# A change to a kernel

A Trainium2 kernel in raw Bass. Each change is traced through the code before it is run; then its result is given, and at the end why.

## The inputs

From the reference program:

~~~python
D_MODEL = 1024
BATCH = 1
SEQ = 1024
DEPTH = 1
DEC_BATCH = 8
DEC_SEQ = 1
PAST_LEN = 2048
PAGE_SIZE = 128
ATT_HEADS = 16
ATT_KV_HEADS = 4
ATT_HEAD_DIM = 64
ATT_GROUP = ATT_HEADS // ATT_KV_HEADS
ATT_WIDTH = ATT_HEADS * ATT_HEAD_DIM
KV_WIDTH = ATT_KV_HEADS * ATT_HEAD_DIM
WINDOW = 128
ATT_BLOCK = WINDOW
N_BUCKETS = 32
MAX_DISTANCE = 128
SSD_HEADS = 16
SSD_HEAD_DIM = 64
SSD_WIDTH = SSD_HEADS * SSD_HEAD_DIM
SSD_GROUPS = 2
SSD_HPG = SSD_HEADS // SSD_GROUPS
D_STATE = 128
CONV_WIDTH = 4
CONV_DIM = SSD_WIDTH + 2 * SSD_GROUPS * D_STATE
SSD_CHUNK = 128
MIX_WIDTH = ATT_WIDTH + SSD_WIDTH
IN_SPLITS = (ATT_WIDTH, KV_WIDTH, KV_WIDTH, SSD_WIDTH, CONV_DIM, SSD_HEADS)
IN_COLS = sum(IN_SPLITS)
N_MEM = 256
MEM_HEADS = 4
MEM_HEAD_DIM = D_MODEL // MEM_HEADS
PEER_HEADS = 8
N_KEYS = 128
N_EXPERTS = N_KEYS * N_KEYS
PEER_TOPK = 16
PEER_QDIM = 256
PEER_HALF = PEER_QDIM // 2
PEER_BLOCK = 128
EPS = 1e-6
kernel_name = 'hymba_swa_ssd_peer_memory_step'
~~~

## The kernel

This version passes the check below. Parts that the changes do not touch are left out, as marked.

~~~python
from contextlib import ExitStack
import numpy as np
import concourse.bass as bass
from concourse import mybir
F32 = mybir.dt.float32
U32 = mybir.dt.uint32
ALU = mybir.AluOpType
ACT = mybir.ActivationFunctionType
AX = mybir.AxisListType
P = 128
D = 1024
DB = D // P
SEQ = 1024
TILES = SEQ // P
DEC = 8
# ... lines 16 to 29 left out
MEM_HEADS, MEM_HD = 4, 256
PEER_HEADS, N_KEYS, TOPK = 8, 128, 16
SLOTS = PEER_HEADS * TOPK
EPS = 1e-6
FAR = -1e30
BANK = 512
class Event:
    def __init__(self, sem, per=1, unit=1):
        self.sem, self.per, self.unit = sem, per, unit
# ... lines 39 to 82 left out
def attention_prompt(nc, io, psum, shared, w_qkv, w_zx):
    ident, bias, sinks, gain = shared["ident"], shared["bias"], shared["sinks"], shared["gain_mix"]
    with Stage(nc) as stage:
        sb, sem, event = stage.buffer, stage.semaphore, stage.event
        x = sb("att_x", [P, D])
        junk = sb("att_junk", [P, D])
        ms = sb("att_ms", [P, 1])
        rstd = sb("att_rstd", [P, 1])
        half = sb("att_half", [P, 1])
# ... lines 92 to 102 left out
        top = sb("att_top", [P, HEADS])
# ... lines 104 to 127 left out
        ms_ready = event("att_ms_ready")
        rstd_ready = event("att_rstd_ready")
# ... lines 130 to 146 left out
        out_ready = event("att_out_ready")
        stored = event("att_stored", 1, 16)
# ... lines 149 to 164 left out
        def _(sp):
# ... lines 166 to 176 left out
                sp.dma_start(io["rstd"][rows, :], rstd[:]).then_inc(rstd_stored.sem, 16)
# ... lines 178 to 186 left out
            for c in range(3):
                cols = slice(c * BANK, (c + 1) * BANK)
# ... lines 189 to 576 left out
def attention_sample(nc, io, psum, shared, w_qkv, w_zx, own_zx):
    ident, sink, gain = shared["ident"], shared["sink_col"], shared["gain_mix"]
    KEYS = WINDOW + 1
    with Stage(nc) as stage:
        sb, sem = stage.buffer, stage.semaphore
        x = sb("sat_x", [DEC, D])
        junk = sb("sat_junk", [DEC, D])
        ms = sb("sat_ms", [DEC, 1])
        rstd = sb("sat_rstd", [DEC, 1])
        half = sb("sat_half", [DEC, 1])
# ... lines 587 to 596 left out
        top = sb("sat_top", [HEADS, DEC])
# ... lines 598 to 606 left out
        x_turned, ms_ready, rstd_ready = sem("sat_x_turned"), sem("sat_ms_ready"), sem("sat_rstd_ready")
# ... lines 608 to 612 left out
        oms_ready, orstd_ready, out_ready = sem("sat_oms_ready"), sem("sat_orstd_ready"), sem("sat_out_ready")
        stored = sem("sat_stored")
# ... lines 615 to 641 left out
        def _(pe):
            def project_zx(i):
                cols, bank = zx_cols(i), zx_chunks[i][1]
# ... lines 645 to 695 left out
        def _(act):
            def take_zx(i):
                cols, bank = zx_cols(i), zx_chunks[i][1]
# ... lines 699 to 703 left out
            act.wait_ge(rstd_ready, 1)
# ... lines 705 to 718 left out
            nc.scalar.activation(junk[:], o[:], ACT.Square, accum_out=ms[:]).then_inc(oms_ready, 1)
# ... lines 720 to 723 left out
        def _(pool):
            nc.gpsimd.memset(half[:], -0.5)
            for root, ready, done in ((rstd, ms_ready, rstd_ready), (orstd, oms_ready, orstd_ready)):
# ... lines 727 to 729 left out
                nc.gpsimd.tensor_tensor(root[:], ms[:], half[:], ALU.pow).then_inc(done, 1)
        @block.vector
        def _(dve):
            nc.vector.memset(q_heads[:], 0.0)
            dve.wait_ge(x_turned, 1)
            nc.vector.tensor_tensor(hT[:], psum[0][:, 0:DB * DEC].rearrange("p (b t) -> p b t", b=DB),
                                    gain[:, :, None].broadcast_to([P, DB, DEC]), ALU.mult).then_inc(hT_ready, 1)
            dve.wait_ge(rstd_ready, 1)
            dve.wait_ge(projected, 3)
            nc.vector.tensor_scalar(kv[:], psum[3][0:DEC, :], rstd[:], None, ALU.mult).then_inc(kv_ready, 1)
# ... lines 740 to 791 left out
            nc.vector.tensor_scalar(o[:], o[:], orstd[:], None, ALU.mult).then_inc(out_ready, 1)
def ssd_prompt(nc, io, psum, shared, w_zx, own_zx):
    ident, tri, ones, conv = (shared[k] for k in ("ident", "tri", "ones", "conv"))
    NH = SSD_HEADS
    with Stage(nc) as stage:
        sb, sem, event = stage.buffer, stage.semaphore, stage.event
        junk = sb("ssd_junk", [P, D])
        rstd, yms, yrstd = (sb("ssd_" + n, [P, 1]) for n in ("rstd", "yms", "yrstd"))
        half, part = sb("ssd_half", [P, 1]), sb("ssd_part", [P, 1])
# ... lines 801 to 856 left out
        y_gated, out_ready = event("ssd_y_gated"), event("ssd_out_ready")
        state_ready = event("ssd_state_ready")
        stored = event("ssd_stored", 1, 16)
# ... lines 860 to 885 left out
        def _(sp):
# ... lines 887 to 890 left out
            def store(t):
                sp.wait_ge(out_ready.sem, out_ready.this(t))
                sp.dma_start(io["mixed"][bass.ds(t * P, P), D:2 * D], out_rows[:]).then_inc(stored.sem, 16)
# ... lines 894 to 924 left out
            sp.wait_ge(stored.sem, stored.this(TILES - 1))
# ... lines 926 to 1043 left out
        def _(act):
# ... lines 1045 to 1109 left out
            def load_rstd(u):
                act.dma_start(rstd[:], io["rstd"][bass.ds(u * P, P), :]).then_inc(rstd_in.sem, 16)
# ... lines 1112 to 1188 left out
        def _(dve):
# ... lines 1190 to 1206 left out
            def scaled(t):
                dve.wait_ge(stored.sem, stored.last(t))
# ... lines 1209 to 1211 left out
                dve.sem_inc(out_ready.sem, 1)
# ... lines 1213 to 1217 left out
            def middle(u):
                dve.wait_ge(rstd_in.sem, rstd_in.this(u))
                for name, at in (("x0", 0), ("x2", 2)):
                    src, free = full(name, u)
                    nc.vector.tensor_scalar(xbc[:, at * BANK:(at + 1) * BANK], src[:], rstd[:], None, ALU.mult).then_inc(free, 1)
# ... lines 1223 to 1225 left out
                nc.vector.scalar_tensor_tensor(dt_raw[:], src[:, 0:NH], rstd[:], dt_bias[:], ALU.mult, ALU.add).then_inc(free, 1)
# ... lines 1227 to 1256 left out
            def finish(t):
                for g in range(SSD_G):
                    src, free = full(f"yd{g}", t)
                    cols = slice(g * BANK, (g + 1) * BANK)
                    nc.vector.tensor_tensor(y[:, cols], y[:, cols], src[:], ALU.add).then_inc(free, 1)
# ... lines 1262 to 1270 left out
                for g in range(SSD_G):
                    src, free = full(f"st{g}", t)
                    cols = slice(g * BANK, (g + 1) * BANK)
                    nc.vector.tensor_tensor(state[:, cols], state[:, cols], src[:], ALU.add).then_inc(free, 1)
# ... lines 1275 to 1360 left out
def memory_kv_and_sample_step(nc, io, psum, shared, mkT, mv, w_out, w_mo, own_x, mixed_rows, w_out_in, rows_in, own_in):
    ident, gain = shared["ident"], shared["gain_mem"]
    MT = N_MEM // P
    NH = SSD_HEADS
    with Stage(nc) as stage:
        sb, sem = stage.buffer, stage.semaphore
        w_mk, w_mv = w_mo, sb("w_mv", [P, DB, D])
        x, junk = sb("mem_x", [P, MT, D]), sb("mem_junk", [P, D])
        hT = sb("mem_hT", [P, MT, DB, P])
        mk = sb("mem_k", [P, MT, D])
        ms, rstd, half = sb("mem_ms", [P, MT]), sb("mem_rstd", [P, MT]), sb("mem_half", [P, MT])
        x_in, wk_in, wv_in = sem("mem_x_in"), sem("mem_wk_in"), sem("mem_wv_in")
        turned, hT_ready, ms_ready, rstd_ready = sem("mem_turned"), sem("mem_hT_ready"), sem("mem_ms_ready"), sem("mem_rstd_ready")
        projected, k_ready, v_ready, k_turned, stored = (sem("mem_" + n) for n in ("projected", "k_ready", "v_ready", "k_turned", "stored"))
# ... lines 1375 to 1382 left out
        state_stored, pairs_stored, y_in, gated, yms_ready, yrstd_ready, out_ready, out_stored = (
            sem("step_" + n) for n in ("state_stored", "pairs_stored", "y_in", "gated", "yms_ready", "yrstd_ready", "out_ready", "out_stored"))
# ... lines 1385 to 1388 left out
        def _(sp):
# ... lines 1390 to 1409 left out
            sp.dma_start(io["p_mem_k"].rearrange("(m p) n -> p m n", p=P), mk[:]).then_inc(stored, 16)
# ... lines 1411 to 1419 left out
            sp.wait_ge(out_ready, 1)
            sp.dma_start(io["mixed"][SEQ:TOKENS, D:2 * D], y[:]).then_inc(out_stored, 16)
            sp.wait_ge(stored, 16)
# ... lines 1423 to 1449 left out
        def _(act):
# ... lines 1451 to 1454 left out
            act.sem_inc(ms_ready, 1)
# ... lines 1456 to 1459 left out
            act.wait_ge(rstd_ready, 1)
# ... lines 1461 to 1466 left out
            for m in range(MT):
                if m == 1:
                    act.wait_ge(gated, 1)
                    nc.scalar.activation(junk[0:DEC, :], y[:], ACT.Square, accum_out=yms[:]).then_inc(yms_ready, 1)
# ... lines 1471 to 1476 left out
        def _(pool):
            nc.gpsimd.memset(half[:], -0.5)
            for src, dst, ready, done, n in ((ms, rstd, ms_ready, rstd_ready, P), (yms, yrstd, yms_ready, yrstd_ready, DEC)):
# ... lines 1480 to 1482 left out
                nc.gpsimd.tensor_tensor(dst[:], src[:], half[0:n, 0:src.shape[-1]], ALU.pow).then_inc(done, 1)
        @block.vector
        def _(dve):
            for m in range(MT):
                for h in range(2):
                    dve.wait_ge(turned, 2 * m + h + 1)
                    nc.vector.tensor_tensor(hT[:, m, 4 * h:4 * h + 4, :], psum[2 * m + h][:].rearrange("p (b t) -> p b t", b=4),
                                            gain[:, 4 * h:4 * h + 4, None].broadcast_to([P, 4, P]), ALU.mult).then_inc(hT_ready, 1)
# ... lines 1491 to 1514 left out
            nc.vector.tensor_scalar(y[:], y[:], yrstd[:], None, ALU.mult).then_inc(out_ready, 1)
# ... lines 1516 to 1520 left out
def memory_read(nc, io, psum, shared, w_out, w_mq, w_mo, mkT, mv, mixed, w_out_in, rows_in, own_in):
    ident = shared["ident"]
    READ = 2
    with Stage(nc) as stage:
        sb, sem, event = stage.buffer, stage.semaphore, stage.event
        x = sb("read_x", [P, D])
        mT = sb("read_mT", [P, 2 * DB, P])
        x1, x2 = sb("read_x1", [P, D]), sb("read_x2", [P, D])
# ... lines 1529 to 1532 left out
        ms, rstd, scale = sb("read_ms", [P, 1]), sb("read_rstd", [P, 1]), sb("read_scale", [P, 1])
        ms2, rstd2 = sb("read_ms2", [P, 1]), sb("read_rstd2", [P, 1])
        half, part = sb("read_half", [P, 1]), sb("read_part", [P, 1])
        top, total = sb("read_top", [P, MEM_HEADS]), sb("read_total", [P, MEM_HEADS])
        xn, gain_ffn = sb("read_xn", [P, D]), sb("read_gain_ffn", [P, D])
# ... lines 1538 to 1551 left out
        ms_ready, rstd_ready = event("read_ms_ready"), event("read_rstd_ready")
# ... lines 1553 to 1555 left out
        x2_ready, stored = event("read_x2_ready"), event("read_stored", 1, 16)
        ms2_ready, rstd2_ready = event("read_ms2_ready"), event("read_rstd2_ready")
        xn_ready, xn_stored = event("read_xn_ready"), event("read_xn_stored", 1, 16)
        gain_in = sem("read_gain_in")
        block = stage.block()
        @block.sync
        def _(sp):
# ... lines 1563 to 1570 left out
            def store_x2(t):
                sp.wait_ge(x2_ready.sem, x2_ready.this(t))
                sp.dma_start(io["x2"][rows(t), :], x2[:]).then_inc(stored.sem, 16)
            def store_xn(t):
                sp.wait_ge(xn_ready.sem, xn_ready.this(t))
# ... lines 1576 to 1583 left out
            sp.dma_start(gain_ffn[:], io["norm_ffn_w"].broadcast_to([P, D])).then_inc(gain_in, 16)
# ... lines 1585 to 1593 left out
            sp.wait_ge(stored.sem, stored.this(READ - 1))
# ... lines 1595 to 1701 left out
        def _(act):
# ... lines 1703 to 1712 left out
            def turn(t):
# ... lines 1714 to 1716 left out
                act.sem_inc(ms_ready.sem, 1)
# ... lines 1718 to 1739 left out
        def _(pool):
# ... lines 1741 to 1743 left out
            pool.sem_inc(rstd_ready.sem, 1)
# ... lines 1745 to 1756 left out
        def _(dve):
# ... lines 1758 to 1761 left out
            def with_gain(dst, gain, prefix, first, t, n):
                for h in range(n):
                    src, free = full(f"{prefix}{first + h}", t)
                    nc.vector.tensor_tensor(dst[:, 4 * h:4 * h + 4, :], src[:].rearrange("p (b t) -> p b t", b=4),
                                            gain[:, 4 * h:4 * h + 4, None].broadcast_to([P, 4, P]), ALU.mult).then_inc(free, 1)
# ... lines 1767 to 1772 left out
            def ffn_rows(t):
                if t == 0:
                    dve.wait_ge(gain_in, 16)
# ... lines 1776 to 1779 left out
                dve.sem_inc(xn_ready.sem, 1)
            def turn(t, u, first=False):
                dve.wait_ge(x_in.sem, x_in.this(t))
                for c in range(2):
                    src, free = full(f"r{c}", t)
                    cols = slice(c * BANK, (c + 1) * BANK)
                    nc.vector.tensor_tensor(x1[:, cols], src[:], x[:, cols], ALU.add).then_inc(free, 1)
# ... lines 1787 to 1796 left out
                dve.wait_ge(rstd_ready.sem, rstd_ready.this(t))
# ... lines 1798 to 1815 left out
                dve.wait_ge(stored.sem, stored.last(t))
                for c in range(2):
                    src, free = full(f"y{c}", t)
                    cols = slice(c * BANK, (c + 1) * BANK)
                    nc.vector.tensor_tensor(x2[:, cols], src[:], x1[:, cols], ALU.add).then_inc(free, 1)
# ... lines 1821 to 1828 left out
def memory_read_sample(nc, io, psum, shared, w_out, w_mq, w_mo, x1, mixed, own_in):
    ident = shared["ident"]
    ROWS = DEC * MEM_HEADS
    with Stage(nc) as stage:
        sb, sem = stage.buffer, stage.semaphore
        junk, q = sb("rs_junk", [DEC, D]), sb("rs_q", [DEC, D])
        mT, hT = sb("rs_mT", [P, 2 * DB, DEC]), sb("rs_hT", [P, DB, DEC])
        ms, rstd, half = sb("rs_ms", [DEC, 1]), sb("rs_rstd", [DEC, 1]), sb("rs_half", [DEC, 1])
# ... lines 1837 to 1843 left out
        xn, gain_ffn = sb("rs_xn", [DEC, D]), sb("rs_gain_ffn", [DEC, D])
# ... lines 1845 to 1851 left out
        x1_turned, hT_ready, ms_ready, rstd_ready, projected, q_ready = (
            sem("rs_" + n) for n in ("x1_turned", "hT_ready", "ms_ready", "rstd_ready", "projected", "q_ready"))
# ... lines 1854 to 1860 left out
        gain_in, blank_ready, ms2_ready, rstd2_ready, xn_ready, stored = (
            sem("rs_" + n) for n in ("gain_in", "blank_ready", "ms2_ready", "rstd2_ready", "xn_ready", "stored"))
# ... lines 1863 to 1868 left out
        def _(sp):
            def load_v(b):
                sp.dma_start(v[b], io["cache_mem_v"][b].rearrange("(m p) n -> p m n", p=P)).then_inc(v_in[b % VP], 16)
            sp.dma_start(gain_ffn[:], io["norm_ffn_w"].broadcast_to([DEC, D])).then_inc(gain_in, 16)
            load_v(0)
            sp.wait_ge(blank_ready, 1)
            for name in ("x2", "xn"):
                sp.dma_start(io[name][TOKENS:SEQ + P, :], blank[:]).then_inc(stored, 16)
# ... lines 1877 to 1887 left out
            sp.dma_start(io["x2"][SEQ:TOKENS, :], x1[:]).then_inc(stored, 16)
            sp.wait_ge(xn_ready, 1)
            sp.dma_start(io["xn"][SEQ:TOKENS, :], xn[:]).then_inc(stored, 16)
            sp.wait_ge(stored, 64)
# ... lines 1892 to 1940 left out
        def _(act):
            act.wait_ge(x1_ready, 1)
            nc.scalar.activation(junk[:], x1[:], ACT.Square, accum_out=ms[:]).then_inc(ms_ready, 1)
# ... lines 1944 to 1956 left out
            nc.scalar.activation(junk[:], x1[:], ACT.Square, accum_out=ms2[:]).then_inc(ms2_ready, 1)
        @block.gpsimd
        def _(pool):
            nc.gpsimd.memset(blank[:], 0.0).then_inc(blank_ready, 1)
            nc.gpsimd.memset(half[:], -0.5)
            for src, dst, ready, done in ((ms, rstd, ms_ready, rstd_ready), (ms2, rstd2, ms2_ready, rstd2_ready)):
# ... lines 1963 to 1965 left out
                nc.gpsimd.tensor_tensor(dst[:], src[:], half[:], ALU.pow).then_inc(done, 1)
        @block.vector
        def _(dve):
# ... lines 1969 to 1977 left out
            for c in range(2):
                cols = slice(c * BANK, (c + 1) * BANK)
                ins = nc.vector.tensor_tensor(x1[:, cols], psum[1 + c][0:DEC, :], x1[:, cols], ALU.add)
# ... lines 1981 to 1984 left out
            dve.wait_ge(rstd_ready, 1)
            dve.wait_ge(projected, 1)
            for c in range(2):
                ins = nc.vector.tensor_scalar(q[:, c * BANK:(c + 1) * BANK], psum[4 + c][0:DEC, :], rstd[:], MEM_HD ** -0.5, ALU.mult, ALU.mult)
            ins.then_inc(q_ready, 1)
            for b in range(DEC):
                dve.wait_ge(q_wide_ready, b + 1)
                dve.wait_ge(k_in[b], 16)
                for m in range(2):
                    for h in range(MEM_HEADS):
                        cols = slice(h * MEM_HD, (h + 1) * MEM_HD)
                        ins = nc.vector.tensor_tensor_reduce(k[b][:, m, cols], k[b][:, m, cols], q_wide[:, b % 2, cols], 1.0, 0.0,
# ... lines 1997 to 2019 left out
            for c in range(2):
                cols = slice(c * BANK, (c + 1) * BANK)
                ins = nc.vector.tensor_tensor(x1[:, cols], psum[4 + c][0:DEC, :], x1[:, cols], ALU.add)
            dve.drain()
            dve.sem_inc(x2_ready, 1)
            dve.wait_ge(gain_in, 16)
            dve.wait_ge(rstd2_ready, 1)
            nc.vector.scalar_tensor_tensor(xn[:], x1[:], rstd2[:], gain_ffn[:], ALU.mult, ALU.mult).then_inc(xn_ready, 1)
def expert_mix(nc, io, psum, shared, mkT, mv):
    ident = shared["ident"]
    GT = 2
    N = GT * P
    GROUPS = TILES // GT
    RING = 11
    SET = 2
    CHUNKS = 4
    HEAD_TURNS = TOPK // SET
    TILE_TURNS = SLOTS // SET
# ... lines 2038 to 2043 stand in the diff
    OUT_AT, ASK_AT, BACK_AT = 9, 48, 82
    READ_CHUNKS = 4 * DB
# ... lines 2046 to 2074 left out
    def tiles_of(group):
        return GT if group < GROUPS else 1
    with Stage(nc) as stage:
        sb, sem = stage.buffer, stage.semaphore
        ring = sb("ex_ring", [P, RING, 2 * D])
        chunk = sb("ex_chunk", [P, CHUNKS, D])
# ... lines 2081 to 2088 stand in the diff
        top_atf = sb("ex_top_atf", [P, GT, 2, TOPK])
        best, best_at = sb("ex_best", [P, GT, TOPK]), sb("ex_best_at", [P, GT, TOPK], U32)
        digits, digitsf = sb("ex_digits", [P, GT, 2, TOPK], U32), sb("ex_digitsf", [P, GT, 2, TOPK])
        match = sb("ex_match", [P, GT, 2, TOPK, TOPK])
        joined, place = sb("ex_joined", [P, GT, 2, TOPK]), sb("ex_place", [P, GT, TOPK])
# ... lines 2094 to 2101 stand in the diff
        turned_rows = sb("pair_turned_rows", [P, 2 * DB, N])
        mT = turned_rows
        hT, rqT = turned_rows[:, 0:DB, :], turned_rows[:, DB:2 * DB, :]
# ... lines 2105 to 2110 left out
        scale = sb("pair_scale", [P, GT])
        peak, total_p = sb("pair_peak", [P, GT, MEM_HEADS]), sb("pair_total", [P, GT, MEM_HEADS])
        wide = turned_rows[:].rearrange("p b t -> p (b t)").rearrange("p (r n) -> p r n", n=D)
        wide_rows = [wide[:, i, :] for i in range(4)] + [rows[:, 0, :], rows[:, 1, :], x1[:, 0, :], x_rows[:, TILES % 3, :]]
        own_sum = x1[0:DEC, 1, :]
# ... lines 2116 to 2122 stand in the diff
        gathers = sem("ex_gathers")
        dotted, diag_ready, mixed = (sem("ex_" + n) for n in ("dotted", "diag_ready", "mixed"))
# ... lines 2125 to 2131 stand in the diff
        mixed_turned, mT_ready, read_chunks = sem("pair_mixed_turned"), sem("pair_mT_ready"), sem("pair_chunks")
        x1_ready, x1_turned, hT_ready, rqT_ready = (sem("pair_" + n) for n in ("x1_ready", "x1_turned", "hT_ready", "qT_ready"))
        ms1_ready, mean1_ready, rstd1_ready = (sem("pair_" + n) for n in ("ms1_ready", "mean1_ready", "rstd1_ready"))
# ... lines 2135 to 2137 left out
        x2_ready, x2_stored, xn_ready = sem("pair_x2_ready"), sem("pair_x2_stored"), sem("pair_xn_ready")
        block = stage.block()
        @block.sync
        def _(sp):
# ... lines 2142 to 2163 left out
            def load_keys(k):
                if k >= 2:
                    sp.wait_ge(sub_full, k - 1)
                i = k % LOOKS
# ... lines 2168 to 2182 stand in the diff
                if c:
                    sp.wait_ge(mixed_turned, 8 * m + j + 1)
                elif m:
# ... lines 2186 to 2188 left out
            def load_x1(g):
                m = g - 1
                if m:
                    sp.wait_ge(x2_stored, 32 * m)
                    sp.wait_ge(xn_ready, GT * m)
# ... lines 2194 to 2196 left out
            def store_x2(g, a):
                tile = g * GT + a
                sp.wait_ge(x2_ready, GT * (g - 1) + a + 1)
                sp.dma_start(io["x2"][tile * P:(tile + 1) * P, :], x1[:, a, :]).then_inc(x2_stored, 16)
            def load_wide(b):
                sp.dma_start(wide_rows[b], io["xn"][SEQ + b:SEQ + b + 1, :].broadcast_to([P, D])).then_inc(wide_in[b], 16)
# ... lines 2203 to 2205 left out
            load_keys(0)
            load_chunk(1)
            load_keys(1)
# ... lines 2209 to 2215 stand in the diff
                    load_chunk(n)
                for back, i in ((5, 2), (7, 3)):
                    head = head_at(turn, back)
                    if head is not None and 2 * head + i < (GROUPS + 1) * LOOKS:
# ... lines 2220 to 2235 left out
                if turn == ROUTE_AT[GROUPS] - 12:
# ... lines 2237 to 2239 left out
                if turn == ROUTE_AT[GROUPS] + 6:
                    sp.wait_ge(turned, TILES + 1)
                    sp.wait_ge(read_chunks, (GROUPS - 1) * READ_CHUNKS)
# ... lines 2243 to 2261 stand in the diff
            nc.gpsimd.memset(minus_half[:], -0.5)
            nc.gpsimd.iota(count[:], [[1, TOPK]], base=0, channel_multiplier=0, allow_small_or_imprecise_dtypes=True).then_inc(count_ready, 1)
            pool.drain()
            for turn in range(TURNS):
# ... lines 2266 to 2271 left out
                for s in range(SET):
                    n = turn * SET + s
                    if n >= RING:
                        pool.wait_ge(mixed, n - RING + 1)
                        pool.sem_inc(gathers, 1)
                    at = h * TOPK + i * SET + s
                    nc.gpsimd.indirect_dma_start(
                        out=ring[:, n % RING, :], out_offset=None, in_=io["expert_uv"],
                        in_offset=bass.IndirectOffsetOnAxis(ap=idx[:, g % 2, a, at:at + 1], axis=0),
                    ).then_inc(row_in[n % RING], 16)
# ... lines 2282 to 2290 left out
            for b in range(DEC):
                n = TURNS * SET + b
                pool.wait_ge(mixed, n - RING + 1)
                pool.sem_inc(gathers, 1)
                nc.gpsimd.indirect_dma_start(
                    out=ring[:, n % RING, :], out_offset=None, in_=io["expert_uv"],
                    in_offset=bass.IndirectOffsetOnAxis(ap=idxT[:, b:b + 1], axis=0),
                ).then_inc(row_in[n % RING], 16)
# ... lines 2299 to 2301 left out
        def _(pe):
            def turn_rows(tile):
# ... lines 2304 to 2306 left out
                elif tile < TILES:
                    pe.wait_ge(xn_ready, tile - GT + 1)
# ... lines 2309 to 2311 left out
                for h in range(2):
                    for j in range(4):
                        d = 4 * h + j
                        ins = nc.tensor.transpose(psum[2 + 2 * a + h][:, j * P:(j + 1) * P], x_rows[:, tile % 3, d * P:(d + 1) * P], ident[:])
# ... lines 2316 to 2320 left out
            def ask(k, half):
                group, n = k // LOOKS, tiles_of(k // LOOKS) * P
                w = chunk[:, chunk_of["look", k] % CHUNKS, :].rearrange("p (b n) -> p b n", b=DB)
                if half == 0:
# ... lines 2325 to 2329 left out
                for b in range(4 * half, 4 * half + 4):
                    ins = nc.tensor.matmul(psum[6 + k % 2][:, 0:n], w[:, b, :], xT[:, b, 0:n], start=(b == 0), stop=(b == DB - 1))
                if half:
# ... lines 2333 to 2339 left out
            def mix(q):
                tile = q // TILE_TURNS
                pe.wait_ge(diag_ready, q + 1)
                if q % TILE_TURNS == 0 and tile:
                    pe.wait_ge(summed, tile)
# ... lines 2345 to 2352 stand in the diff
                for j in range(4):
                    ins = nc.tensor.transpose(out[:, j * P:(j + 1) * P], blocks[:, j * P:(j + 1) * P], ident[:])
                return ins
            def read(g, r):
# ... lines 2357 to 2384 left out
                if ASK_AT <= r < ASK_AT + 2 * DB:
                    d, half = (r - ASK_AT) // 2, (r - ASK_AT) % 2
                    w = chunk[:, chunk_of["read", m * READ_CHUNKS + 2 * DB + d] % CHUNKS, :].rearrange("p (b n) -> p b n", b=DB)
                    if half == 0:
# ... lines 2389 to 2391 left out
                    if d >= 4 and half == 0:
                        pe.wait_ge(rqT_ready, 8 * m + d - 3)
                    for b in range(4 * half, 4 * half + 4):
                        ins = nc.tensor.matmul(psum[2 + d % 4][:, 0:N], w[:, b, :], hT[:, b, :],
                                               start=(b == 0), stop=(b == DB - 1), skip_group_check=True)
                    if half:
# ... lines 2398 to 2440 left out
            def turn_own():
                pe.wait_ge(idxf_ready, 1)
                pe.wait_ge(gates_ready, (GROUPS + 1) * PEER_HEADS)
                pe.wait_ge(xT_ready, TILES + 1)
                nc.tensor.transpose(psum[5][:, 0:DEC], idxf[:], ident[0:DEC, 0:DEC])
                nc.tensor.transpose(psum[5][:, 32:32 + DEC], gates[0:DEC, GROUPS % 2, 0, :], ident[0:DEC, 0:DEC]).then_inc(own_turned, 1)
            def mix_own():
                pe.wait_ge(sub_ready, (GROUPS + 1) * LOOKS)
                for b in range(DEC):
# ... lines 2450 to 2452 left out
                    pe.wait_ge(row_in[n % RING], 16 * (n // RING + 1))
# ... lines 2454 to 2477 left out
        def _(act):
# ... lines 2479 to 2500 left out
            def weights(q):
# ... lines 2502 to 2509 left out
                for s in range(SET):
                    at = h * TOPK + i * SET + s
                    nc.scalar.activation(weight[:, q % 2, s:s + 1], gates[:, g % 2, a, at:at + 1], ACT.Copy, scale=dots[:, q % 8, s:s + 1])
                act.drain()
# ... lines 2514 to 2520 stand in the diff
                if r in (43, 44):
                    a = r - 43
                    act.wait_ge(x1_ready, GT * m + a + 1)
                    nc.scalar.activation(rows[:, a, :], x1[:, a, :], ACT.Square, accum_out=ms1[:, a:a + 1])
# ... lines 2525 to 2530 left out
                if 67 <= r < 71:
# ... lines 2532 to 2534 left out
                    for e in range(2):
                        h = 2 * n + e
                        nc.scalar.activation(p[:, a, h, :], psum[2 + i][:, e * N_MEM:(e + 1) * N_MEM], ACT.Exp,
                                             bias=peak[:, a, h:h + 1], scale=scale[:, a:a + 1], accum_out=total_p[:, a, h:h + 1])
# ... lines 2539 to 2550 left out
                if r in (100, 101):
                    a = r - 100
                    act.wait_ge(x2_ready, GT * m + a + 1)
                    nc.scalar.activation(rows[:, a, :], x1[:, a, :], ACT.Square, accum_out=ms2[:, a:a + 1])
                    act.drain()
                    act.sem_inc(ms2_ready, 1)
            def weigh_own(z):
                cols = slice(z * OWN, (z + 1) * OWN)
                act.wait_ge(own_dotted, (z + 1) * OWN)
                nc.scalar.activation(own_dots[:, cols], own_dots[:, cols], ACT.Gelu).then_inc(own_gelu, 1)
            def squares_own():
                act.wait_ge(own_summed, 1)
                act.wait_ge(mean_ready, TILES)
                for c in range(2):
                    nc.scalar.activation(junk[0:DEC, :], own_sum[:, c * BANK:(c + 1) * BANK], ACT.Square, accum_out=ms[0:DEC, c:c + 1])
                    act.drain()
                act.sem_inc(ms_ready, 1)
# ... lines 2568 to 2576 stand in the diff
                if turned_at(turn, 2) is not None:
                    place_rows(turned_at(turn, 2))
                for i in range(2):
# ... lines 2580 to 2598 left out
        def _(dve):
# ... lines 2600 to 2685 left out
            def product(n):
# ... lines 2687 to 2692 left out
                dve.wait_ge(row_in[n % RING], 16 * (n // RING + 1))
# ... lines 2694 to 2698 left out
            def read(g, r):
# ... lines 2700 to 2710 left out
                if r in (42, 43):
# ... lines 2712 to 2714 left out
                    for c in range(2):
                        cols = slice(c * BANK, (c + 1) * BANK)
                        nc.vector.tensor_tensor(x1[:, a, cols], psum[2 + 2 * a + c][:], x1[:, a, cols], ALU.add)
# ... lines 2718 to 2725 left out
                if r == 48:
                    dve.wait_ge(ms1_ready, GT * (m + 1))
                    nc.vector.tensor_scalar(mean1[:], ms1[:], 1.0 / D, EPS, ALU.mult, ALU.add).then_inc(mean1_ready, 1)
                if r == 62:
                    dve.wait_ge(rstd1_ready, m + 1)
                    nc.vector.tensor_scalar(scale[:], rstd1[:], MEM_HD ** -0.5, None, ALU.mult)
                    dve.drain()
                if 66 <= r < 70:
# ... lines 2734 to 2738 left out
                    nc.vector.tensor_scalar(peak[:, a, 2 * n:2 * n + 2], peak[:, a, 2 * n:2 * n + 2], scale[:, a:a + 1], -1.0, ALU.mult, ALU.mult).then_inc(peak_ready, 1)
# ... lines 2740 to 2749 left out
                if r in (99, 100):
                    a = r - 99
                    dve.wait_ge(read_chunks, (m + 1) * READ_CHUNKS)
                    for c in range(2):
                        cols = slice(c * BANK, (c + 1) * BANK)
                        nc.vector.tensor_tensor(x1[:, a, cols], psum[2 + 2 * a + c][:], x1[:, a, cols], ALU.add)
                    dve.drain()
                    dve.sem_inc(x2_ready, 1)
                if r == 102:
                    dve.wait_ge(ms2_ready, GT * (m + 1))
                    nc.vector.tensor_scalar(mean2[:], ms2[:], 1.0 / D, EPS, ALU.mult, ALU.add).then_inc(mean2_ready, 1)
                if r in (105, 106):
                    a = r - 105
                    dve.wait_ge(rstd2_ready, m + 1)
                    nc.vector.scalar_tensor_tensor(x_rows[:, (g * GT + a) % 3, :], x1[:, a, :], rstd2[:, a:a + 1], gain_ffn[:], ALU.mult, ALU.mult).then_inc(xn_ready, 1)
# ... lines 2765 to 2786 stand in the diff
                dve.wait_ge(own_turned, 1)
                nc.vector.tensor_copy(idxT[:], psum[5][:, 0:DEC]).then_inc(idxT_ready, 1)
# ... lines 2789 to 2791 left out
            def products_own(z):
                for b in range(z * OWN, (z + 1) * OWN):
                    n = TURNS * SET + b
                    dve.wait_ge(row_in[n % RING], 16 * (n // RING + 1))
                    dve.wait_ge(wide_in[b], 16)
                    nc.vector.tensor_tensor_reduce(ring[:, n % RING, 0:D], ring[:, n % RING, 0:D], wide_rows[b], 1.0, 0.0,
                                                   ALU.mult, ALU.add, own_dots[:, b:b + 1]).then_inc(own_dotted, 1)
            def weights_own(z):
                cols = slice(z * OWN, (z + 1) * OWN)
                dve.wait_ge(own_gelu, z + 1)
                nc.vector.tensor_tensor(own_weight[:, cols], own_dots[:, cols], gateT[:, cols], ALU.mult)
                dve.drain()
                at = bass.AP(own[:].tensor, own[:, z * OWN, z * OWN:z * OWN + 1].offset, [list(own[:].ap[0]), [DEC + 1, OWN]])
                nc.vector.tensor_copy(at, own_weight[:, cols]).then_inc(own_ready, 1)
            def total_own():
                dve.wait_ge(own_mixed, 1)
                dve.wait_ge(own_res_in, 16)
                for c in range(2):
                    cols = slice(c * BANK, (c + 1) * BANK)
                    ins = nc.vector.tensor_tensor(own_sum[:, cols], psum[6 + c][0:DEC, :], own_sum[:, cols], ALU.add)
                ins.then_inc(own_summed, 1)
# ... lines 2813 to 2821 stand in the diff
                for i in range(2):
                    head = head_at(turn, 7 + 2 * i)
# ... lines 2824 to 2837 left out
                if turn >= 0:
                    product(turn * SET + 1)
# ... lines 2840 to 2858 left out
                if turn >= TILE_TURNS and t == 8:
                    averaged(tile - 1)
# ... lines 2861 to 2869 left out
            averaged(TILES - 1)
            products_own(1)
# ... lines 2872 to 2878 stand in the diff
    large = BUCKETS // 2 + (np.log(np.maximum(n, 1).astype(np.float32) / np.float32(BUCKETS // 2)) / np.log(128 / (BUCKETS // 2))
                            * (BUCKETS - BUCKETS // 2)).astype(np.int32)
    return np.where(n < BUCKETS // 2, n, np.minimum(large, BUCKETS - 1))
def constants():
# ... lines 2883 to 2888 left out
    return {
        "ident": np.eye(P, dtype=np.float32),
# ... lines 2891 to 2901 left out
def program(nc, io):
    with ExitStack() as scope:
        def sb(name, shape, dt=F32):
            return scope.enter_context(nc.sbuf_tensor(name, shape, dt))
        psum = [scope.enter_context(nc.psum_tensor(f"psum{b}", [P, BANK], F32)) for b in range(8)]
        shared = {
            "ident": sb("ident", [P, P]),
# ... lines 2909 to 2914 left out
        with ExitStack() as ssd:
            for name in ("tri", "ones"):
                shared[name] = ssd.enter_context(nc.sbuf_tensor(name, [P, P], F32))
            w_zx = ssd.enter_context(nc.sbuf_tensor("w_zx", [P, DB, IN_COLS - 1536], F32))
            own_zx = ssd.enter_context(nc.sbuf_tensor("sample_zx", [DEC, IN_COLS - 1536], F32))
            with ExitStack() as attention:
                w_qkv = attention.enter_context(nc.sbuf_tensor("w_qkv", [P, DB, 1536], F32))
                with ExitStack() as window:
                    shared["bias"] = window.enter_context(nc.sbuf_tensor("bias", [P, HEADS, 2 * P], F32))
# ... lines 2924 to 2928 left out
        with ExitStack() as memory:
            w_out = memory.enter_context(nc.sbuf_tensor("w_out", [P, 2 * DB, D], F32))
            x1 = memory.enter_context(nc.sbuf_tensor("sample_x1", [DEC, D], F32))
# ... lines 2932 to 2967 left out
    arrays, io = {}, {}
# ... lines 2969 to 2974 left out
        io[name] = nc.dram_tensor(f"in_{name}", a.shape, mybir.dt.from_np(a.dtype), kind="ExternalInput").ap()
    for name, (shape, _) in _OUTS.items():
        io[name] = nc.dram_tensor(f"out_{name}", shape, F32, kind="ExternalOutput").ap()
    for name, shape in _SCRATCH.items():
        io[name] = nc.dram_tensor(f"scratch_{name}", shape, F32, kind="Internal").ap()
# ... lines 2980 to 2982 left out
~~~

## The check

Each version is built for the chip and then run in the instruction-level simulator with its race detector on. The run must end, and the outputs must be finite and agree with the reference within bounds. A version can fail by a data race, a semaphore race, a deadlock, NaN or inf, wrong values, a read of memory that it has not written, or a refusal by the build. The simulator fills memory that was never written with NaN and refuses most reads of bytes that still belong to an earlier tile. The race detector takes semaphore waits and drains, with what follows from them, as order. Queue order serves between TensorE's matmuls and transposes, except in the row-tile case below; on another engine it does not order a compute instruction's write after an earlier compute instruction's read, whatever the distance. It also counts as data races, when nothing orders them, two engines on one PSUM bank and 32-partition quadrant, reads included; two matmuls from different row tiles of one tiling mode into one bank and quadrant; and two Pool instructions in which different Q7 cores both read or both write the same 16 partitions, the cores being counted from each operand's start partition. A wait on an engine's compute instruction covers its earlier compute instructions. Most reads of SBUF or PSUM bytes last written under another tensor's name are refused, padding included.

## Change 1, to the kernel above

~~~diff
--- before.py
+++ after.py
@@ -2038,6 +2038,7 @@
     TURNS = TILES * TILE_TURNS
     LOOKS = 2 * PEER_HEADS
     OWN = DEC // 2
+    HP = P // 2
     READ_AT = {1: 0, 2: 120, 3: 248}
     ROUTE_AT = {0: -17, 1: 111, 2: 231, 3: 359, 4: 424}
     FIRST = ROUTE_AT[0] - 4
@@ -2081,8 +2082,9 @@
         idx, gates = sb("ex_idx", [P, 2, GT, SLOTS], U32), sb("ex_gates", [P, 2, GT, SLOTS])
         x_rows = sb("ex_x_rows", [P, 3, D])
         xT = sb("ex_xT", [P, DB, N])
-        res, junk = sb("ex_res", [P, D]), sb("ex_junk", [P, BANK])
-        gain, gain_ffn = sb("ex_gain", [P, D]), sb("ex_gain_ffn", [P, D])
+        res, junk = sb("ex_res", [P, 2, BANK]), sb("ex_junk", [P, BANK])
+        gain, gain_ffn = sb("ex_gain", [P, BANK]), sb("ex_gain_ffn", [P, D])
+        gain_own = gain_ffn[0:DEC, :]
         keys = sb("ex_keys", [P, 2, N_KEYS])
         qT, sub = sb("ex_qT", [P, 2, N]), sb("ex_sub", [P, 2, GT, N_KEYS])
         top, top_at = sb("ex_top", [P, GT, 2, TOPK]), sb("ex_top_at", [P, GT, 2, TOPK], U32)
@@ -2094,8 +2096,9 @@
         powers, esum = sb("ex_powers", [P, 2, GT, TOPK]), sb("ex_esum", [P, GT])
         count = sb("ex_count", [P, TOPK])
         dots, weight = sb("ex_dots", [P, 8, SET]), sb("ex_weight", [P, 2, SET])
-        diag = sb("ex_diag", [P, 3, SET, P])
-        ms, mean, rstd, minus_half = sb("ex_ms", [P, 2]), sb("ex_mean", [P, 1]), sb("ex_rstd", [P, 1]), sb("ex_minus_half", [P, 2])
+        diag, unit = sb("ex_diag", [P, 3, SET, HP]), sb("ex_unit", [P, HP])
+        ms, mean, rstd, minus_half = sb("ex_ms", [P, 2]), sb("ex_mean", [P, 2]), sb("ex_rstd", [P, 2]), sb("ex_minus_half", [P, 2])
+        upper, both = sb("ex_upper", [HP, 2]), sb("ex_both", [P, 2])
         idxf, idxT, gateT = sb("ex_idxf", [DEC, SLOTS]), sb("ex_idxT", [P, DEC], U32), sb("ex_gateT", [P, DEC])
         own_dots, own_weight, own = sb("ex_own_dots", [P, DEC]), sb("ex_own_weight", [P, DEC]), sb("ex_own", [P, DEC, DEC])
         cand = match[:, :, 0].rearrange("p a i j -> p a (i j)")
@@ -2116,7 +2119,7 @@
         x_in, res_in = [sem(f"ex_x_in{i}") for i in range(3)], sem("ex_res_in")
         turned, xT_ready = sem("ex_turned"), sem("ex_xT_ready")
         chunk_in, keys_in = [sem(f"ex_chunk_in{i}") for i in range(CHUNKS)], [sem(f"ex_keys_in{i}") for i in range(2)]
-        gain_in, count_ready = sem("ex_gain_in"), sem("ex_count_ready")
+        gain_in, count_ready, unit_ready = sem("ex_gain_in"), sem("ex_count_ready"), sem("ex_unit_ready")
         q_full, qT_ready, sub_full, sub_ready, sub_used = (sem("ex_" + n) for n in ("q_full", "qT_ready", "sub_full", "sub_ready", "sub_used"))
         shifted, exp_ready, idx_ready, gates_ready = (sem("ex_" + n) for n in ("shifted", "exp_ready", "idx_ready", "gates_ready"))
         row_in = [sem(f"ex_row_in{r}") for r in range(RING)]
@@ -2125,7 +2128,7 @@
         summed, ms_ready, mean_ready, rstd_ready, out_ready = (sem("ex_" + n) for n in ("summed", "ms_ready", "mean_ready", "rstd_ready", "out_ready"))
         stored = sem("ex_stored")
         idxf_ready, own_turned, idxT_ready = sem("ex_idxf_ready"), sem("ex_own_turned"), sem("ex_idxT_ready")
-        wide_in, own_res_in = [sem(f"ex_wide_in{b}") for b in range(DEC)], sem("ex_own_res_in")
+        wide_in, own_res_in, gain_own_in = [sem(f"ex_wide_in{b}") for b in range(DEC)], sem("ex_own_res_in"), sem("ex_gain_own_in")
         own_dotted, own_gelu, own_ready, own_mixed = (sem("ex_" + n) for n in ("own_dotted", "own_gelu", "own_ready", "own_mixed"))
         own_summed, own_stored = sem("ex_own_summed"), sem("ex_own_stored")
         mixed_in, x1_in = [sem(f"pair_mixed_in{i}") for i in range(2)], sem("pair_x1_in")
@@ -2168,15 +2171,19 @@
                 sp.dma_start(keys[:, k % 2, :], io["route_keys"][i * P:(i + 1) * P, :]).then_inc(keys_in[k % 2], 16)
             def load_x(tile, i):
                 sp.dma_start(x_rows[:, tile % 3, :], io["xn"][tile * P:(tile + 1) * P, :]).then_inc(x_in[i], 16)
+            def quarters(name, tile):
+                return io[name][tile * P:(tile + 1) * P, :].rearrange("(r i) (c j) -> c i r j", r=2, c=2)
             def load_res(tile):
                 if tile:
-                    sp.wait_ge(stored, 16 * tile)
+                    sp.wait_ge(stored, 32 * tile)
                 if tile >= GT:
                     sp.wait_ge(x2_stored, 32 * (tile // GT))
-                sp.dma_start(res[:], io["x2"][tile * P:(tile + 1) * P, :]).then_inc(res_in, 16)
+                for c in range(2):
+                    sp.dma_start(res[c * HP:(c + 1) * HP, :, :], quarters("x2", tile)[c]).then_inc(res_in, 16)
             def store(tile):
                 sp.wait_ge(out_ready, tile + 1)
-                sp.dma_start(io["y_prompt"][tile * P:(tile + 1) * P, :], res[:]).then_inc(stored, 16)
+                for c in range(2):
+                    sp.dma_start(quarters("y_prompt", tile)[c], res[c * HP:(c + 1) * HP, :, :]).then_inc(stored, 16)
             def load_mixed(g, j):
                 m, a, c = g - 1, j % 2, j // 2
                 tile = g * GT + a
@@ -2209,7 +2216,8 @@
             load_chunk(2)
             load_chunk(3)
             sp.dma_start(gain_ffn[:], io["norm_ffn_w"].broadcast_to([P, D])).then_inc(gain_in, 16)
-            sp.dma_start(gain[:], io["final_norm_w"].broadcast_to([P, D])).then_inc(gain_in, 16)
+            for c in range(2):
+                sp.dma_start(gain[c * HP:(c + 1) * HP, :], io["final_norm_w"][:, c * BANK:(c + 1) * BANK].broadcast_to([HP, BANK])).then_inc(gain_in, 16)
             load_res(0)
             for turn in range(FIRST, TURNS):
                 for n in loads_at(turn):
@@ -2243,19 +2251,21 @@
                     sp.wait_ge(ms2_ready, GT * (GROUPS - 1))
                     sp.wait_ge(x2_stored, 32 * (GROUPS - 1))
                     sp.dma_start(own_sum, io["x2"][SEQ:TOKENS, :]).then_inc(own_res_in, 16)
+                    sp.wait_ge(xn_ready, GT * (GROUPS - 1))
+                    sp.dma_start(gain_own, io["final_norm_w"].broadcast_to([DEC, D])).then_inc(gain_own_in, 16)
                     for b in range(DEC):
                         load_wide(b)
             store(TILES - 1)
             sp.wait_ge(out_ready, TILES + 1)
             sp.dma_start(io["y_sample"], own_sum).then_inc(own_stored, 16)
             sp.wait_ge(own_stored, 16)
-            sp.wait_ge(stored, 16 * TILES)
+            sp.wait_ge(stored, 32 * TILES)
             sp.wait_ge(x2_stored, 32 * (GROUPS - 1))
         @block.gpsimd
         def _(pool):
             def root(tile):
                 pool.wait_ge(mean_ready, tile + 1)
-                nc.gpsimd.tensor_tensor(rstd[:], mean[:], minus_half[:, 0:1], ALU.pow).then_inc(rstd_ready, 1)
+                nc.gpsimd.tensor_tensor(rstd[:], mean[:], minus_half[:], ALU.pow).then_inc(rstd_ready, 1)
             def read_root(g, src, dst, ready, done):
                 pool.wait_ge(ready, g)
                 nc.gpsimd.tensor_tensor(dst[:], src[:], minus_half[:], ALU.pow).then_inc(done, 1)
@@ -2345,8 +2355,10 @@
                 for s in range(SET):
                     n = q * SET + s
                     pe.wait_ge(row_in[n % RING], 16 * (n // RING + 1))
-                    for c in range(2):
-                        ins = nc.tensor.matmul(psum[c][:], diag[:, q % 3, s, :], ring[:, n % RING, D + c * BANK:D + (c + 1) * BANK],
+                    for r, c in ((0, 0), (1, 1), (0, 1), (1, 0)):
+                        half = slice(r * HP, (r + 1) * HP)
+                        ins = nc.tensor.matmul(psum[r][c * HP:(c + 1) * HP, :], diag[half, q % 3, s, :],
+                                               ring[half, n % RING, D + c * BANK:D + (c + 1) * BANK],
                                                start=(n % SLOTS == 0), stop=(n % SLOTS == SLOTS - 1), skip_group_check=True)
                     ins.then_inc(mixed, 1)
             def turn_blocks(out, blocks):
@@ -2514,7 +2526,7 @@
                 if q >= 3:
                     act.wait_ge(mixed, (q - 2) * SET)
                 for s in range(SET):
-                    ins = nc.scalar.activation(diag[:, q % 3, s, :], ident[:], ACT.Copy, scale=weight[:, q % 2, s:s + 1])
+                    ins = nc.scalar.activation(diag[:, q % 3, s, :], unit[:], ACT.Copy, scale=weight[:, q % 2, s:s + 1])
                 ins.then_inc(diag_ready, 1)
             def read(g, r):
                 m = g - 1
@@ -2568,9 +2580,10 @@
             def squares(tile):
                 act.wait_ge(summed, tile + 1)
                 for c in range(2):
-                    nc.scalar.activation(junk[:], res[:, c * BANK:(c + 1) * BANK], ACT.Square, accum_out=ms[:, c:c + 1])
+                    nc.scalar.activation(junk[:], res[:, c, :], ACT.Square, accum_out=ms[:, c:c + 1])
                     act.drain()
                 act.sem_inc(ms_ready, 1)
+            act.wait_ge(unit_ready, 1)
             for turn in range(FIRST, TURNS):
                 if turn >= 0:
                     weights(turn)
@@ -2765,22 +2778,33 @@
                     dve.drain()
             def total(tile):
                 dve.wait_ge(mixed, (tile + 1) * SLOTS)
-                dve.wait_ge(res_in, 16 * (tile + 1))
-                for c in range(2):
-                    cols = slice(c * BANK, (c + 1) * BANK)
-                    ins = nc.vector.tensor_tensor(res[:, cols], psum[c][:], res[:, cols], ALU.add)
+                dve.wait_ge(res_in, 32 * (tile + 1))
+                for r in range(2):
+                    ins = nc.vector.tensor_tensor(res[:, r, :], psum[r][:], res[:, r, :], ALU.add)
                 ins.then_inc(summed, 1)
                 dve.drain()
             def averaged(tile):
                 dve.wait_ge(ms_ready, tile + 1)
                 if tile:
                     dve.wait_ge(rstd_ready, tile)
-                nc.vector.tensor_tensor(ms[:, 0:1], ms[:, 0:1], ms[:, 1:2], ALU.add)
-                dve.drain()
-                nc.vector.tensor_scalar(mean[:], ms[:, 0:1], 1.0 / D, EPS, ALU.mult, ALU.add).then_inc(mean_ready, 1)
+                nc.vector.tensor_copy(upper[:], ms[HP:P, :])
+                dve.drain()
+                nc.vector.tensor_tensor(both[0:HP, :], ms[0:HP, :], upper[:], ALU.add)
+                dve.drain()
+                nc.vector.tensor_copy(both[HP:P, :], both[0:HP, :])
+                dve.drain()
+                nc.vector.tensor_scalar(mean[:], both[:], 1.0 / D, EPS, ALU.mult, ALU.add).then_inc(mean_ready, 1)
+            def averaged_own():
+                dve.wait_ge(ms_ready, TILES + 1)
+                dve.wait_ge(rstd_ready, TILES)
+                nc.vector.tensor_tensor(ms[0:DEC, 0:1], ms[0:DEC, 0:1], ms[0:DEC, 1:2], ALU.add)
+                dve.drain()
+                nc.vector.tensor_scalar(mean[0:DEC, 0:1], ms[0:DEC, 0:1], 1.0 / D, EPS, ALU.mult, ALU.add).then_inc(mean_ready, 1)
             def normed(tile):
                 dve.wait_ge(rstd_ready, tile + 1)
-                nc.vector.scalar_tensor_tensor(res[:], res[:], rstd[:], gain[:], ALU.mult, ALU.mult).then_inc(out_ready, 1)
+                for r in range(2):
+                    ins = nc.vector.scalar_tensor_tensor(res[:, r, :], res[:, r, :], rstd[:, r:r + 1], gain[:], ALU.mult, ALU.mult)
+                ins.then_inc(out_ready, 1)
             def turn_idx():
                 nc.vector.tensor_copy(idxf[:], idx[0:DEC, GROUPS % 2, 0, :]).then_inc(idxf_ready, 1)
             def take_own():
@@ -2813,9 +2837,11 @@
                 dve.drain()
             def normed_own():
                 dve.wait_ge(rstd_ready, TILES + 1)
-                nc.vector.scalar_tensor_tensor(own_sum, own_sum, rstd[0:DEC], gain[0:DEC, :], ALU.mult, ALU.mult).then_inc(out_ready, 1)
+                dve.wait_ge(gain_own_in, 16)
+                nc.vector.scalar_tensor_tensor(own_sum, own_sum, rstd[0:DEC, 0:1], gain_own, ALU.mult, ALU.mult).then_inc(out_ready, 1)
+            nc.vector.tensor_tensor(unit[:], ident[:, 0:HP], ident[:, HP:P], ALU.add).then_inc(unit_ready, 1)
             dve.wait_ge(count_ready, 1)
-            dve.wait_ge(gain_in, 32)
+            dve.wait_ge(gain_in, 48)
             for turn in range(FIRST, TURNS):
                 if turn >= 0:
                     product(turn * SET)
@@ -2872,7 +2898,7 @@
             weights_own(1)
             normed(TILES - 1)
             total_own()
-            averaged(TILES)
+            averaged_own()
             normed_own()
 def buckets(distance):
     n = np.arange(distance + 1)
~~~

### Trace

1. Hunks in order.
 - `HP = P // 2` is 64.
 - `res` becomes [P,2,BANK], `gain` [P,BANK], and `gain_own` is `gain_ffn[0:DEC, :]`.
 - `diag` narrows to [P,3,SET,64]. `unit`, `upper` and `both` are new, and `mean`/`rstd` become [P,2].
 - `unit_ready` and `gain_own_in` are new semaphores.
 - `load_res` and `store` issue two DMAs each through `quarters`, so the `stored` counts become 32 per tile.
 - `gain` loads in two halves, and `gain_own` loads late.
 - `root` takes `minus_half[:]`.
 - `mix` issues four 64x64 matmuls per slot into psum[0] and psum[1].
 - ACT scales `unit` and reads `res[:, c, :]`.
 - DVE `total`, `averaged`, `averaged_own`, `normed`, `normed_own`, the `unit` build and the `gain_in` 48 wait change.

2. Layout algebra. `unit = ident[:,0:64] + ident[:,64:128]` is 1 where p % 64 == j. For r=1, c=0, lhsT is `diag[64:128,...]` [64,64], diagonal with weight[64+i]. rhs is `ring[64:128, n % RING, D:D+512]`, and the output is psum[1][0:64,:]. So psum[r][c*64+i, j] holds token r*64+i, column c*512+j. `quarters` uses "(r i) (c j) -> c i r j", so index c gives [64,2,512] and `res[c*64+i, r, j]` is x2 row r*64+i, column c*512+j. `total` adds psum[r] to `res[:, r, :]`. The coordinates agree, and the store inverts the same map.

3. Do two row tiles meet in one bank? The Trainium skill says two TensorE writes from different row tiles into one bank and quadrant collide. Row start 0 is only r=0, which writes psum[0]; row start 64 is only r=1, which writes psum[1]. In the order (0,0),(1,1),(0,1),(1,0), each bank sees one row tile, on partitions 0-63 or 64-127. Other printed matmuls use psum[2] to psum[7].

4. Does the second `start` in a bank wipe the first group? At n % 128 == 0, (0,0) starts on psum[0] quadrants 0-1 and (0,1) on quadrants 2-3. The skill states that the cleared zero region is the bank times the quadrants written. Partial sums of quadrants 0-1 keep their bits at n=1, and `skip_group_check=True` stays. All 128 partitions of both banks are written before `total` reads them.

5. Release after `mix`. `mixed` rises on (1,0), the fourth matmul, in row tile 1. Could (0,1) in row tile 0 still be reading `diag` or `ring`? The skill says matmuls complete in program order and that one increment on the last tile is sound; the check also lets a wait cover the earlier instructions. For q=3, ACT waits `mixed` 2, the two slots of q=0, then rewrites diag slot 0. For n=11, the pool waits `mixed` 1 before rewriting ring slot 0. For tile 1, PE waits `summed` 1; that increment sits on the r=1 add and covers the r=0 add.

6. `unit`. DVE builds it as its first printed instruction, with no wait before it, and increments `unit_ready`. ACT waits 1 before its loop, so the first `diag` read finds it written. `ident` comes from program scope and was used by earlier stages; its load line is left out. Both inputs start at partition 0, so the quadrant rule is kept.

7. `res` semaphores. Tile 0: two loads bring `res_in` to 32, and `total(0)` waits 32. `store(0)` brings `stored` to 32, and `load_res(1)` waits 32*1. Tile 7: `load_res` waits 224, `total` 256, and the end waits 256 on `stored`. Two DMAs share a semaphore, but every wait needs the full sum of all issued so far, since the next load follows the store that follows `out_ready`. No partial total can satisfy a wait.

8. `gain`. Row c*64+i receives `final_norm_w[:, c*512:(c+1)*512]`, matching `res`. There are now three DMAs on `gain_in`, hence 48. Two-dimensional slicing needs `final_norm_w` to be [1,D]; its shape is set in lines left out, so this stays a small open risk.

9. `averaged`. ACT writes ms[c*64+i, r], half of the square sum of token r*64+i. `upper` receives ms[64:128]. `both[0:64]` sums the halves, both inputs starting at partition 0. `both[64:128]` copies that sum. `mean` is [P,2]. Each read after write has a `dve.drain()` between. Next tile: `upper` is rewritten after the previous tile's drain following its reader. `both` is rewritten after the new drain following the `upper` copy, which covers the previous `tensor_scalar` read. `mean` is rewritten only after `rstd_ready >= tile`, so `root` has read it.

10. Can ACT overwrite `ms` while DVE still reads it? `squares(tile+1)` waits `summed` tile+2, raised by a DVE add issued after `averaged(tile)`, which runs at t == 8 of the next tile. `squares_own` waits `mean_ready` 8. That increment now sits on an instruction reading `both`, but the `ms` reads precede it with drains between. Both orders hold.

11. `root`: `mean`, `minus_half` and `rstd` are all [P,2], on SBUF. For tile 8, only `mean[0:8,0:1]` is new; the rest holds the finite values of tile 7. `rstd` is overwritten after `mean_ready` 9, which follows `normed(7)` on DVE, so its reads are covered. `normed` uses `rstd[:, r:r+1]`, the column of token r*64+i, and `out_ready` is on the second instruction, covering the first.

12. `gain_own` reuses bytes of `gain_ffn`. Could a reader of the old gain remain? The printed reader is the `xn_ready` instruction at r in (105, 106), for groups 1 to 3: six increments. SP waits GT*(GROUPS-1) = 6 before the load. Does that wait stall? Group 3's r=106 falls at about turn 354 and the SP wait at turn 430, so it does not depend on later SP work. `normed_own` waits `gain_own_in` 16, and all its operands start at partition 0. `averaged_own` waits `ms_ready` 9 and `rstd_ready` 8 before rewriting `mean`.

13. Space: `gain` loses 2048 bytes and `diag` 1536 per partition; the additions are a few hundred. The total falls. The fp32 64x64 tiles start at partitions 0 and 64, which the skill allows as tile positions; on fp32 as such in tiling, the Trainium skill does not say.

14. Weighing: no fault was found. The riskiest access is the four interleaved row and column tiles; `psum[r][c * HP:(c + 1) * HP, :]` closes it, giving each row tile its own bank and each column tile its own quadrants. The remaining doubt is the unseen shape of `final_norm_w` and the builder's view of these tiles. The version is expected to pass.

Verdict before the run: it passes the check (chance of passing: 82 in 100).

### Result

The version passed the check. It also gave the right result on a Trainium2 chip.

## Why change 1 passed

A near version was refused by the build:

~~~text
AssertionError: ran out of SBUF while allocating tensor pair_rstd2 (dt.float32[128, 2]); need 8B, have 24B (base=229320, top=229344)
  line 3003, in kernel: program(nc, io)
  line 2961, in program: expert_mix(nc, io, psum, shared, mkT, mv)
  line 2112, in expert_mix: ms2, mean2, rstd2 = sb("pair_ms2", [P, GT]), sb("pair_mean2", [P, GT]), sb("pair_rstd2", [P, GT])
  line 66, in buffer: return self.scope.enter_context(self.nc.sbuf_tensor(name, shape, dt))
~~~

From that version to this one:

~~~diff
--- before.py
+++ after.py
@@ -2084,5 +2084,6 @@
         xT = sb("ex_xT", [P, DB, N])
         res, junk = sb("ex_res", [P, 2, BANK]), sb("ex_junk", [P, BANK])
-        gain, gain_own, gain_ffn = sb("ex_gain", [P, BANK]), sb("ex_gain_own", [DEC, D]), sb("ex_gain_ffn", [P, D])
+        gain, gain_ffn = sb("ex_gain", [P, BANK]), sb("ex_gain_ffn", [P, D])
+        gain_own = gain_ffn[0:DEC, :]
         keys = sb("ex_keys", [P, 2, N_KEYS])
         qT, sub = sb("ex_qT", [P, 2, N]), sb("ex_sub", [P, 2, GT, N_KEYS])
@@ -2128,5 +2129,5 @@
         stored = sem("ex_stored")
         idxf_ready, own_turned, idxT_ready = sem("ex_idxf_ready"), sem("ex_own_turned"), sem("ex_idxT_ready")
-        wide_in, own_res_in = [sem(f"ex_wide_in{b}") for b in range(DEC)], sem("ex_own_res_in")
+        wide_in, own_res_in, gain_own_in = [sem(f"ex_wide_in{b}") for b in range(DEC)], sem("ex_own_res_in"), sem("ex_gain_own_in")
         own_dotted, own_gelu, own_ready, own_mixed = (sem("ex_" + n) for n in ("own_dotted", "own_gelu", "own_ready", "own_mixed"))
         own_summed, own_stored = sem("ex_own_summed"), sem("ex_own_stored")
@@ -2218,5 +2219,4 @@
             for c in range(2):
                 sp.dma_start(gain[c * HP:(c + 1) * HP, :], io["final_norm_w"][:, c * BANK:(c + 1) * BANK].broadcast_to([HP, BANK])).then_inc(gain_in, 16)
-            sp.dma_start(gain_own[:], io["final_norm_w"].broadcast_to([DEC, D])).then_inc(gain_in, 16)
             load_res(0)
             for turn in range(FIRST, TURNS):
@@ -2252,4 +2252,6 @@
                     sp.wait_ge(x2_stored, 32 * (GROUPS - 1))
                     sp.dma_start(own_sum, io["x2"][SEQ:TOKENS, :]).then_inc(own_res_in, 16)
+                    sp.wait_ge(xn_ready, GT * (GROUPS - 1))
+                    sp.dma_start(gain_own, io["final_norm_w"].broadcast_to([DEC, D])).then_inc(gain_own_in, 16)
                     for b in range(DEC):
                         load_wide(b)
@@ -2836,8 +2838,9 @@
             def normed_own():
                 dve.wait_ge(rstd_ready, TILES + 1)
-                nc.vector.scalar_tensor_tensor(own_sum, own_sum, rstd[0:DEC, 0:1], gain_own[:], ALU.mult, ALU.mult).then_inc(out_ready, 1)
+                dve.wait_ge(gain_own_in, 16)
+                nc.vector.scalar_tensor_tensor(own_sum, own_sum, rstd[0:DEC, 0:1], gain_own, ALU.mult, ALU.mult).then_inc(out_ready, 1)
             nc.vector.tensor_tensor(unit[:], ident[:, 0:HP], ident[:, HP:P], ALU.add).then_inc(unit_ready, 1)
             dve.wait_ge(count_ready, 1)
-            dve.wait_ge(gain_in, 64)
+            dve.wait_ge(gain_in, 48)
             for turn in range(FIRST, TURNS):
                 if turn >= 0:
~~~

The tightest place is SBUF space. The near version gave the own-token gain a buffer of its own, `sb("ex_gain_own", [DEC, D])`. A buffer of 8 rows still takes its row bytes on every partition, here 1024 fp32 = 4096 B. The message says that `pair_rstd2` needs 8 B and then reports "have 24B", with base 229320 and top 229344. The 24 equals top minus base, yet 8 fits in 24, so the message alone does not show the exact shortfall; the allocator's rounding is not printed.

This version adds no such bytes: `gain_own = gain_ffn[0:DEC, :]`. The reuse is safe only because the old gain's readers have finished. The last printed reader is the `scalar_tensor_tensor` at `r in (105, 106)`, which increments `xn_ready`: 2 per group over groups 1 to 3, so 6. `sp.wait_ge(xn_ready, GT * (GROUPS - 1))` waits for 2*3 = 6 before the new load, and `dve.wait_ge(gain_own_in, 16)` holds `normed_own` until the load has landed.

The four matmuls per slot also hold: `psum[r]` gives each row tile its own bank, which answers the PSUM page's rule on row tiles.

The trace in hindsight. The forecast was right. Steps 3, 4 and 12 decided it: row tiles in separate banks, zero regions per quadrant, and the reuse of `gain_ffn` behind `xn_ready` 6. Step 13 is right that "The total falls": `gain` loses 2048 B and `diag` 3*2*64*4 = 1536 B, and the additions (`unit` 256 B, `upper`, `both` and the wider `mean` and `rstd` a few bytes) leave a fall of about 3.2 KiB. The step only leaves out the margin, which the near version's extra 4096 B overran. The pass settles the open doubts on the shape of `final_norm_w` and on 64 by 64 fp32 tiles, the latter on the chip too. `ident`'s load and other `psum` users rested on left-out lines.

To carry over. When a change reuses a buffer's bytes to save SBUF, count the increments of its last reader against the wait before the new load; when it adds a buffer of few rows, count its row bytes on all 128 partitions.
